# A change to a kernel

A Trainium2 kernel in raw Bass. Each change is traced through the code before it is run; then its result is given, and at the end why.

## The inputs

From the reference program:

~~~python
D_MODEL = 1024
BATCH = 1
SEQ = 512
DEPTH = 1
HEAD_DIM = 64
RWKV_HEADS = 16
RWKV_DIM = RWKV_HEADS * HEAD_DIM
DECAY_LORA = 64
AAA_LORA = 64
GATE_LORA = 160
GN_EPS = HEAD_DIM * 1e-5
RWKV_IN = 3 * RWKV_DIM + DECAY_LORA + AAA_LORA + GATE_LORA
DIL_GROUPS = ((128, 1), (512, 4), (2048, 16))
HEADS_PER_GROUP = 4
ATTN_HEADS = 3 * HEADS_PER_GROUP
ATTN_DIM = ATTN_HEADS * HEAD_DIM
ATTN_OUT_DIM = HEADS_PER_GROUP * HEAD_DIM
IN_SPLITS = (RWKV_DIM, RWKV_DIM, RWKV_DIM, DECAY_LORA, AAA_LORA, GATE_LORA,
             ATTN_DIM, ATTN_DIM, ATTN_DIM, D_MODEL, D_MODEL)
N_IN = RWKV_IN + 3 * ATTN_DIM + 2 * D_MODEL
MEM_LEN = 256
XATTN_HEADS = 4
XATTN_HEAD_DIM = D_MODEL // XATTN_HEADS
FFN_DIM = 4 * D_MODEL
NORM_EPS = 1e-6
DEPTH_2 = 2
F_WIDTH = D_MODEL
F_GROUP_DIM = 128
F_GROUPS = F_WIDTH // F_GROUP_DIM
RET_HEADS = 4
RET_DK = D_MODEL // RET_HEADS
RET_DV = D_MODEL // RET_HEADS
RET_QK = RET_HEADS * RET_DK
RET_V = RET_HEADS * RET_DV
CHUNK = 128
N_MOD = 6
def setup_inputs(seed=0):
    out = dict(first_inputs(seed))
    for name, value in second_inputs(seed + 1).items():
        if name != "x":
            out[name + "_2"] = value
    return out
def setup_inputs(seed=0):
    import zlib
    import numpy as np
    out = dict(_drawn_inputs(seed))
    spreads = {}
    factors = {'norm_mix_g': 3.945,
     'w2': 3.452,
     'a0': 4.133,
     'k_k': 5.35,
     'k_a': 3.173,
     'gn_w': 8.0,
     'gn_b': 8.0,
     'norm_x_g': 8.0,
     'norm_mem_g': 8.0,
     'norm_ffn_g': 3.089,
     'norm1_g_2': 7.319,
     'norm2_g_2': 6.045,
     'conv_b_2': 6.457,
     'final_g_2': 2.843}
    for name, (base, spread) in spreads.items():
        noise = np.random.default_rng([zlib.crc32(name.encode()), seed]).standard_normal(out[name].shape)
        drawn = base * np.exp(spread * noise) if base else spread * noise
        out[name] = __import__('jax').numpy.asarray(drawn.astype(out[name].dtype))
    for name, factor in factors.items():
        out[name] = (out[name] * factor).astype(out[name].dtype)
    return out
~~~

## The kernel

This version passes the check below. Parts that the changes do not touch are left out, as marked.

~~~python
import itertools
from contextlib import ExitStack
import numpy as np
import concourse.bass as bass
from concourse import mybir
P = 128
F32 = mybir.dt.float32
F32R = mybir.dt.float32r
ALU = mybir.AluOpType
ACT = mybir.ActivationFunctionType
AX_X = mybir.AxisListType.X
D = 1024
S = 512
# ... lines 14 to 18 left out
PAIRS = 8
# ... lines 20 to 134 left out
            self.tiles[t]["bank"] = BANKS - 1
# ... lines 136 to 168 left out
        p.tiles[t]["bank"] = j % (BANKS - 1)
# ... lines 170 to 182 left out
        p.tiles[t]["bank"] = 3 * j
    for j, t in enumerate(range(*p.stages["x_q"])):
        p.tiles[t]["bank"] = (2, 1, 0, 3)[j % 4]
    p.split("n_ffn", "A1", 8, "x_q")
    before = "x_out"
# ... lines 188 to 191 left out
        before = f"down{c}"
# ... lines 193 to 206 left out
        before = f"ret_out{l}"
# ... lines 208 to 214 left out
def build_program(nc, plan, ap, out):
# ... lines 216 to 230 left out
    with ctx:
# ... lines 232 to 234 left out
        def sem(name):
            if name not in sems:
                sems[name] = ctx.enter_context(nc.semaphore(name))
            return sems[name]
# ... lines 239 to 260 left out
        psum = ctx.enter_context(nc.psum_tensor("bank", [P, 8, 512], F32))
# ... lines 262 to 415 left out
        spare = small[:, 4 * ADA - 1:4 * ADA]
        half_k_a, rest_k_a = small[:, 0:KT], small[:, KT:2 * KT]
        def shifts_of(l, i):
            return mods[:, ADA * l + 24 * i:ADA * l + 24 * i + KT]
        ADA_SPAN, ADA_LATE = 2 * FF1 - KT, 2
        def ada_units(i):
            return range(2 * ADA * i // ADA_SPAN, 2 * ADA * (i + 1) // ADA_SPAN)
        block = ctx.enter_context(nc.Block())
        def bank_of(t):
            return tiles[t]["bank"]
        def evacuated(eng, t):
            eng.wait_ge(sem(f"bank_free{bank_of(t)}"), tiles[t]["use"])
        def all_evacuated(eng, stage):
            for t in tiles[stages[stage][1] - 1]["on"].values():
                evacuated(eng, t)
        def unit_free(eng, u):
            signal, value = UNIT_FREE[u]
            eng.wait_ge(sem(signal), value)
        NOW = list(range(stages["qk1"][0], stages["v1"][1])), list(range(stages["lora"][0], stages["rkv0"][1]))
        SLOTS = [(8, 8, 0), (8, 8, 0), (8, 8, 8), (8, 8, 8), (4, 4, 0), (8, 4, 0), (4, 8, 0), (8, 8, 0)]
        def att_width(it):
            return ((it % TC + 1) * 2 + min(it % TC + 1, 2)) * P
        def turned_banks(it):
            return [(b, 512 * i, min(512, 2 * att_width(it) - 512 * i)) for i, b in enumerate((4, 5, 6, 0, 1))
                    if 512 * i < 2 * att_width(it)]
        def slot_pieces(it, part):
            n = sum(sum(x) for x in SLOTS[:it]) + sum(SLOTS[it][:part])
            return range(n, n + SLOTS[it][part])
        def slot_tiles(it, part):
            ts = NOW[0] + NOW[1]
            return [ts[n // KT] for n in slot_pieces(it, part) if n % KT == KT - 1]
        def units_until(end):
            at = {}
            for j, t in enumerate(NOW[0] + NOW[1]):
                for i, (u, _, _) in enumerate(tiles[t]["blocks"]):
                    at[u] = KT * j + i
            return max([min(at)] + [u + RING for u in at if at[u] <= end])
        assert sum(map(sum, SLOTS)) == KT * (len(NOW[0]) + len(NOW[1])) and sum(map(sum, SLOTS[:TC])) == KT * len(NOW[0])
        def tile_done(eng, t):
            eng.wait_ge(sem("tile_done"), t + 1)
        VALUE_UNITS = [b[0] for b in tiles[stages["mem_v"][0]]["blocks"][::2]] + [
            b[0] for b in tiles[stages["mem_v"][0] + 2]["blocks"][::2]]
        FOURIER_TILES = [t for l in range(LAYERS) for t in plan.gates[f"fourier_out{l}"][1]]
        SUM_UNITS, DIFFERENCE_UNITS = [], {}
        for l in range(LAYERS):
            for p in range(KT // 2):
                u, v = (tiles[plan.folded[l][what, p]]["blocks"][0][0] for what in ("even", "odd"))
                DIFFERENCE_UNITS[v] = len(SUM_UNITS)
                SUM_UNITS.append(u)
            SUM_UNITS += [tiles[t]["blocks"][0][0] for t in plan.gates[f"fourier_out{l}"][1]]
        BY_VECTOR = [VALUE_UNITS[3], VALUE_UNITS[6], tiles[stages["x_q"][0] + 1]["blocks"][0][0]]
        GATE_UNITS = [tiles[plan.gates[f"fourier_out{l}"][0][KT - 1]]["blocks"][0][0] for l in range(LAYERS)]
        OPENING_GATES = [tiles[plan.gates[f"fourier_out{l}"][0][5]]["blocks"][0][0] for l in range(LAYERS)]
        MIDDLE_UNITS = [tiles[plan.folded[l]["middle"]]["blocks"][0][0] for l in range(LAYERS)]
        def middle_columns(x):
            return x.rearrange("p (k f) -> p k f", f=P)[:, :, 0:KT]
        def low_made(eng, u):
            if u in BY_VECTOR:
                eng.wait_ge(sem("w_low_vector"), BY_VECTOR.index(u) + 1)
            else:
                eng.wait_ge(sem("w_low"), u + 1 - sum(1 for v in BY_VECTOR if v <= u))
        def weights_of(u):
            if u in SUM_UNITS:
                return W_SUMS[:, SUM_UNITS.index(u) % 2, :]
            if u in DIFFERENCE_UNITS:
                return W_DIFFERENCES[DIFFERENCE_UNITS[u] % 2]
            return w_raw[:, u % RAWS, :]
        STEPS = [("aB", "v"), ("bM", "v"), ("X0", "a"), ("P1", "v"), ("kM", "v"), ("D1", "v"), ("tV", "a"),
                 ("P2", "v"), ("X1", "a"), ("zz", "a"), ("D2", "v"), ("X2", "a"), ("P3", "v"), ("D3", "v"),
                 ("tK", "a"), ("P4", "v"), ("X3", "a"), ("D4", "v"), ("Z", "a"), ("X4", "a"), ("P5", "v"),
                 ("tA", "a"), ("D5", "v"), ("tB", "a"), ("X5", "a"), ("TAX", "a"), ("N", "v"), ("RM", "v"),
                 ("scan", "v"), ("Y", "a")]
        STEP_AT, EMPTIED = [], {}
        for p in range(PAIRS):
            for name, e in STEPS:
                if name != "zz" or p + 1 < PAIRS:
                    EMPTIED[name, p] = e, 1 + sum(1 for key in STEP_AT if EMPTIED[key][0] == e)
                    STEP_AT.append((name, p))
        STEP_NO = {key: n for n, key in enumerate(STEP_AT)}
        def emptied(eng, name, p):
# ... lines 496 to 504 stand in the diff
            return slot_of(name, p)[:, :, 0:4 * w].rearrange("p b (d s) -> p b d s", s=w)
        def by_token(x):
            return x.rearrange("p d h s -> p h d s")
        def by_head(x):
            return x.rearrange("p (d r) s -> p r d s", r=2)
        HALVES = slice(0, CH), slice(CH, P)
        def state(c):
            return SC_[:, c, :] if c > 1 else NP_[:, 0, :]
        def by_chunk(a):
            return a.rearrange("p (c t) -> p c t", t=CH)
        SIDE = [(n, 0) for n in ("zw", "za", "kb")]
        for p in range(PAIRS + 1):
            for n, q in (("bo", p), ("ty", p - 1), ("ks", p + 1), ("zg", p - 1), ("kb", p + 1)):
                if 0 <= q < PAIRS:
                    SIDE.append((n, q))
        SIDE_AT = {}
        for n, key in enumerate(SIDE):
            SIDE_AT[key] = n
        def side_free(eng, name, p):
            if SIDE_AT[name, p]:
                eng.wait_ge(sem("side_emptied"), SIDE_AT[name, p])
        def side_made(eng, name, p):
            eng.wait_ge(sem("side_made"), sum(1 for n, _ in SIDE[:SIDE_AT[name, p] + 1] if n != "kb"))
        def rsqrt(n):
            return stats[:, n % 2, :]
        def beside(p):
            if p + 2 < PAIRS:
                return list(range(*stages[f"rkv{p + 2}"]))
            t = stages["gate_a"][0] + 4 * (p + 2 - PAIRS)
            return list(range(t, t + 4))
        NORMS = ["mix", "mem", "x", "ffn", "final", "n2_0", "n1_1", "n2_1", "out"]
        CLOSED = {"final": f"down{len(chunks_of(FF1)) - 1}"}
        for l in range(LAYERS):
            CLOSED[f"n2_{l}"] = f"out{l}"
            CLOSED["out" if l == LAYERS - 1 else f"n1_{l + 1}"] = f"ff_out{l}_{len(chunks_of(FF2)) - 1}"
        FULL = KT - TAIL
        def squares_before(name):
            return sum(FULL + 2 * TAIL if n in CLOSED else KT for n in NORMS[:NORMS.index(name)])
        def half_square(name, j, h):
            return squares_before(name) + FULL + TAIL * h + j - FULL
        def half_tile(name, j):
            return TAIL * list(CLOSED).index(name) + j - FULL
        LATE_AT, STAT_AT, CAST_AT = (1, 3, 5), 7, (0, 2, KT - 1)
        def half_cols(h):
            return slice(W2 * h, W2 * (h + 1))
        def late_at(name):
            return (1, 3, 4) if name == "out" else LATE_AT
        def stat_at(name):
            return 6 if name == "out" else STAT_AT
        def split_source(q, cols):
            if conv[q][3] == slice(0, S):
                return tmp[:, q % 2, cols]
            return normalised_half(q)
        def raw_free(eng, u):
            if u in SUM_UNITS:
                eng.wait_ge(sem("w_summed"), SUM_UNITS.index(u) + 1)
            elif u in DIFFERENCE_UNITS:
                eng.wait_ge(sem("w_summed"), DIFFERENCE_UNITS[u] + 1)
            else:
                low_made(eng, u)
        def normalised_half(q):
            for l in range(LAYERS):
                if 0 <= q - splits[f"n1_{l}"][0] < KT:
                    return FIRST_HALF[:, q - splits[f"n1_{l}"][0], 0:W2]
                if 0 <= q - splits[f"n1_{l}"][1] + KT < KT:
                    return SECOND_HALF[:, q - splits[f"n1_{l}"][1] + KT, 0:W2]
            return banks[5 + q % 2][:, 0:W2]
        def half_bank(h):
            return banks[7 if h else 4]
        def half_requests(name):
            t = stages[CLOSED[name]][1] - 1
            n = TC if name == "final" else TC // 2
            return [(t, n, spare_slots(name)), (t, n, 3)] if name != "out" else [(t, n, 0)] * 2
        def spare_slots(name):
            t0, t1 = stages[CLOSED[name]][0] + FULL, stages[CLOSED[name]][1] - 1
            return RING - 1 - tiles[t1]["blocks"][-1][0] + tiles[t0]["blocks"][0][0]
        REQUESTS = [(None, TC)]
        REQUESTS += [(stages["rkv0"][1] - 1, 2 * TC, 3)]
        for p in range(PAIRS):
            last = stages[f"rkv{p + 1}"][1] - 1 if p + 1 < PAIRS else stages["gate_a"][0] + 3
# ... lines 585 to 676 left out
        def _(pe):
            seen = {"low": 0, "weights": 0, "folded": 0, "spectrum": 0}
            def tile(t, first_conv, n=S, only=None, half=None, norm=None, scaled=True, inside=None):
# ... lines 680 to 685 left out
                late = KT if conv[first_conv][3] == half_cols(0) and half != 0 else 0
                src = acts[T["src"]] if scaled else acts["A2"]
                dst = banks[bank_of(t)]
                for i, (u, col, k) in enumerate(T["blocks"]):
# ... lines 690 to 696 left out
                    made = first_conv + late + k + 1
# ... lines 698 to 1000 left out
            def start_group(name, p):
                n = STEP_NO[name, p] - 2
# ... lines 1003 to 1005 left out
            def to_tokens(name, p, lhs, rhs, w=CH):
# ... lines 1007 to 1012 left out
                mm.then_inc(sem("rw_made"), 1)
            def to_heads(name, p, *terms, w=CH):
# ... lines 1015 to 1021 left out
                mm.then_inc(sem("rw_made"), 1)
            def turned(name, p, src):
# ... lines 1024 to 1026 left out
                mm.then_inc(sem("rw_made"), 1)
            def turned_a(p):
# ... lines 1029 to 1033 left out
                mm.then_inc(sem("rw_made"), 1)
            def next_rates(p):
# ... lines 1036 to 1039 left out
                mm.then_inc(sem("rw_made"), 1)
            def values_inside(o, p):
# ... lines 1042 to 1050 left out
                mm.then_inc(sem("rw_inside"), 1)
            def values_of_states(o, p):
                for d in range(NC // 2):
                    for h, from_rows in enumerate(HALVES):
                        for r in range(2):
                            c = 2 * d + r
                            if c:
                                mm = nc.tensor.matmul(o[HALVES[r ^ h], h, CH * d:CH * (d + 1)], ARs[p % 2][from_rows, c, 1, :],
                                                      state(c)[from_rows], start=False, stop=True, skip_group_check=True)
                mm.then_inc(sem("rw_made"), 1)
# ... lines 1061 to 1125 left out
            def removals(p):
                pe.wait_ge(sem("rw_a"), p + 1)
                pe.wait_ge(sem("rw_b"), p + 1)
                to_tokens("aB", p, lambda rows, c: ARs[p % 2][rows, c, 0, :], lambda rows, c: BK[rows, c, :])
            for p in range(PAIRS):
# ... lines 1131 to 1134 left out
                more = p + 1 < PAIRS
                def ahead_side(name):
                    if more:
# ... lines 1138 to 1152 left out
                def scan_step(b, c):
# ... lines 1154 to 1158 left out
                    mm.then_inc(sem("rw_made" if c == NC - 2 else "rw_stepped"), 1)
# ... lines 1160 to 1165 left out
                emptied(pe, "aB", p)
# ... lines 1167 to 1169 left out
                emptied(pe, "aB", p)
# ... lines 1171 to 1173 left out
                to_tokens("kM", p, lambda rows, c: KK_[rows, c, :], lambda rows, c: AR[rows, c, :, :], P)
                raised(1)
                pieces(1)
                turned("tV", p, V)
                pieces(1)
                emptied(pe, "D1", p)
                below(2)
                pieces(1)
                emptied(pe, "D1", p)
                solved(1)
                if more:
                    next_rates(p)
                else:
                    pieces(1)
                raised(2)
                pieces(2)
                emptied(pe, "D2", p)
                solved(2)
                emptied(pe, "D2", p)
                below(3)
                side("ty", p - 1)
                pieces(1)
                raised(3)
                turned("tK", p, flat(KK_))
                pieces(1)
                emptied(pe, "D3", p)
                below(4)
                emptied(pe, "D3", p)
                solved(3)
                pieces(2)
                raised(4)
                pe.wait_ge(sem("values_centred"), p + 1)
                emptied(pe, "kM", p)
                to_heads("Z", p, (of(LAK), of(VT_)))
                pieces(1)
                emptied(pe, "D4", p)
                solved(4)
                pieces(1)
                emptied(pe, "D4", p)
                below(5)
                turned_a(p)
                raised(5)
                ahead_side("ks")
                turned("tB", p, flat(BK))
                emptied(pe, "D5", p)
                solved(5)
                if p:
                    side("zg", p - 1)
                else:
                    pieces(1)
                emptied(pe, "X5", p)
                emptied(pe, "tA", p)
                emptied(pe, "Z", p)
                to_tokens("TAX", p, left, lambda rows, c: AZ[rows, c, :, :], P)
                if more:
                    pieces_until(piece[0] + 1, inside=lambda: side("kb", p + 1))
                else:
                    pieces(2)
                emptied(pe, "tK", p)
                emptied(pe, "tB", p)
                emptied(pe, "TAX", p)
                to_heads("N", p, (lambda rows, d, h: RBB[rows, d, 2 * h + 1, :], of(TAZ, CH, P)), (of(KT_), of(VT_)))
                emptied(pe, "tB", p)
                emptied(pe, "TAX", p)
                to_heads("RM", p, (of(TAZ, 0, CH), lambda rows, d, h: RBB[rows, d, 2 * h:2 * h + 2, :]), w=P)
                pieces(2)
                b = start_group("scan", p)
                pe.wait_ge(sem("rw_mcx"), p + 1)
                scan_step(b, 1)
                pieces(1)
                scan_step(b, 2)
                pieces(1)
                scan_step(b, 3)
                pieces(1)
                scan_step(b, 4)
                pieces(1)
                scan_step(b, 5)
                pieces(1)
                scan_step(b, 6)
                y = start_group("Y", p)
# ... lines 1254 to 1263 stand in the diff
            for i in range(3):
                tile(t0 + i, splits["y_attn"][0])
            side("ty", PAIRS - 1)
            tile(t0 + 3, splits["y_attn"][0])
            tile(t0 + 4, splits["y_attn"][0])
            side("zg", PAIRS - 1)
            for t in range(t0 + 5, t1):
                tile(t, splits["y_attn"][0])
            stage("gate_r", "n_mix")
            stage("rwkv_out", "y_rwkv")
            for i, t in enumerate(range(*stages["mix_out"])):
                for k in range(KT):
                    if i == 4 and k == 4:
                        sum_last("mem", M)
                    tile(t, splits["merged"][0], only=k)
                if i == 4:
                    spread(banks[4], M)
            for i, t in enumerate(range(*stages["mem_k"])):
                tile(t, splits["n_mem"][0], M)
                if i == 4:
                    sum_last("x")
                if i == 5:
                    spread(banks[4])
            for t in range(*stages["mem_v"], 2):
                together((t, t + 1), "n_mem")
            def x_query(j):
                tile(stages["x_q"][0] + j, splits["n_x"][0])
            x_out = stages["x_out"][0]
            def x_out_blocks(j, blocks):
                for k in blocks:
                    tile(x_out + j, splits["x_o"][0], only=k)
            def x_query_blocks(j, blocks):
                for k in blocks:
                    tile(stages["x_q"][0] + j, splits["n_x"][0], only=k)
            opening("x_q", "n_x", 2)
            x_query_blocks(2, range(3))
            for hd in range(XH):
                for d in range(2):
                    evacuated(pe, stages["x_q"][0] + 2 * hd + d)
                if hd == 0:
                    all_evacuated(pe, "mem_v")
                else:
                    pe.wait_ge(sem("x_scored"), TC * hd)
                for c in range(TC):
                    for n, (k, (a, b)) in enumerate(itertools.product(range(2), HI_LO)):
                        mm = nc.tensor.matmul(banks[4 + c // 2][:, M * (c % 2):M * (c % 2 + 1)],
                                              XQS[a][:, (2 * hd + k) % 4, c * P:(c + 1) * P], KMS[b][:, 2 * hd + k, :],
                                              start=(n == 0), stop=(n == 5))
                    if c % 2:
                        mm.then_inc(sem("x_raw"), 1)
                if hd == 0:
                    x_query_blocks(2, range(3, KT))
                elif hd + 1 < XH:
                    x_query(2 * hd + 2)
                else:
                    x_out_blocks(0, range(6))
                    x_out_blocks(1, range(1))
                pe.wait_ge(sem("x_p"), hd + 1)
                if hd:
                    pe.wait_ge(sem("tmp_ready"), splits["x_o"][0] + 2 * hd)
                for m in range(2):
                    for c in range(TC):
                        mm = nc.tensor.transpose(banks[6 + m][:, c * P:(c + 1) * P], XP[:, c, m * P:(m + 1) * P], ident)
                mm.then_inc(sem("x_t"), 1)
                if hd + 1 < XH:
                    x_query(2 * hd + 3)
                else:
                    x_out_blocks(1, range(1, 6))
                pe.wait_ge(sem("x_turned_low"), hd + 1)
                for d in range(2):
                    for n, (m, (a, b)) in enumerate(itertools.product(range(2), HI_LO)):
                        mm = nc.tensor.matmul(banks[6 + d][:], VMS[a][:, m, 256 * hd + P * d:256 * hd + P * (d + 1)],
                                              XPTS[b][:, m, :], start=(n == 0), stop=(n == 5))
                mm.then_inc(sem("x_y"), 1)
            x_out_blocks(2, range(6))
            for j in range(3):
                x_out_blocks(j, range(6, KT))
            for t in range(stages["x_out"][0] + 3, stages["x_out"][1]):
                tile(t, splits["x_o"][0])
            def modulation(b):
# ... lines 1344 to 1509 left out
        def _(act):
# ... lines 1511 to 1745 left out
            for p in range(PAIRS):
                more = p + 1 < PAIRS
                if more:
# ... lines 1749 to 1781 left out
                if more:
# ... lines 1783 to 1785 left out
                if more:
# ... lines 1787 to 1794 left out
                if more:
                    decays(p + 1, 0)
                copied("Z", by_head(AZ[:, :, 1, :]), in_columns("Z", p, CH))
                if more:
                    decays(p + 1, 1)
                solved(4)
                if more:
                    key_squares(p + 1)
                copied("tA", AZ[:, :, 0, :], one_bank("tA").rearrange("p (c s) -> p c s", s=CH))
                if more:
# ... lines 1805 to 1811 left out
                if more:
# ... lines 1813 to 1823 left out
                if more:
                    high_products(p + 1)
                made(act, "Y", p)
                y, o = YT.rearrange("p (d h s) -> p d h s", h=2, s=CH), in_columns("Y", p, CH)
# ... lines 1828 to 1830 left out
                emptied(act, "Y", p)
# ... lines 1832 to 2155 left out
        def _(dve):
# ... lines 2157 to 2165 left out
                do(make_op(banks[bank_of(t)]), f"bank_free{bank_of(t)}", tiles[t]["use"])
# ... lines 2167 to 2262 left out
                do(ins, *((f"bank_free{bank_of(t)}", tiles[t]["use"]) if h else ("half_taken", half_tile(name, j) + 1)))
# ... lines 2264 to 2453 left out
            def decayed_a(p):
                dve.wait_ge(sem("rw_w"), 3 * p + 3)
                do(V_.scalar_tensor_tensor(ARs[p % 2][:, :, 0, :], by_chunk(K), -1.0, by_chunk(WX), ALU.mult, ALU.mult), "rw_a")
            def decayed_b(p):
                dve.wait_ge(sem("rw_w"), 3 * p + 2)
                do(V_.scalar_tensor_tensor(BK, by_chunk(A_), 0.5, by_chunk(WI), ALU.mult, ALU.mult), "rw_b")
# ... lines 2460 to 2465 left out
            def chunk_ends(p):
                dve.wait_ge(sem("rw_w"), 3 * p + 1)
                do(V_.tensor_copy(w_ends[:, p % 2, :], by_chunk(W)[:, :, CH - 1]))
# ... lines 2469 to 2496 left out
            def normalise(p):
# ... lines 2498 to 2500 left out
                emptied(dve, "Y", p)
# ... lines 2502 to 2524 left out
            decayed_a(0)
            decayed_b(0)
            decayed_r(0)
            decayed_k(0)
            chunk_ends(0)
            receptances(0)
            for p in range(PAIRS):
                AR = ARs[p % 2]
                more = p + 1 < PAIRS
# ... lines 2534 to 2538 left out
                       "rw_emptied_v")
                triangle = by_token(TRI)
                def below(l):
                    made(dve, f"P{l}", p)
                    do(V_.tensor_tensor(by_head(PX), in_columns(f"P{l}", p, CH), mask(level[:, l, :]), ALU.mult),
                       "rw_emptied_v")
                def raised(l):
                    made(dve, f"D{l}", p)
                    do(V_.tensor_tensor(triangle, triangle, in_columns(f"D{l}", p, CH), ALU.add), "rw_emptied_v")
                w_end = w_ends[:, p % 2, :]
                rm = in_columns("RM", p, P)
                x = by_head(AR[:, :, 1, :])
                def state_map(r, signal="vector_step"):
                    do(V_.tensor_tensor(by_head(MCX[r, :, r]), rm[r, :, :, CH:P], mask(ident_c)[r], ALU.add), signal)
                def scanned(c):
                    last = c == NC - 2
                    if last:
                        made(dve, "scan", p)
                    else:
                        dve.wait_ge(sem("rw_stepped"), p * (NC - 3) + c)
                    do(V_.scalar_tensor_tensor(state(c + 1), slot_of("scan", p)[:, 0, CH * c:CH * (c + 1)],
                                               w_end[:, c:c + 1], NP_[:, c, :], ALU.mult, ALU.add),
                       "rw_emptied_v" if last else "rw_state")
                made(dve, "aB", p)
                do(V_.tensor_tensor(triangle, in_columns("aB", p, CH), mask(level[:, 0, :]), ALU.mult))
                do(V_.tensor_tensor(triangle, triangle, mask(ident_c), ALU.add), "rw_emptied_v")
                low_products(p)
                if p and more:
                    pair_difference(p + 1, 0)
                strictly("bM", LAB)
                inclusive("bM", RBB[:, :, 0:4:2, :])
                if not p:
                    pair_difference(p + 1, 0)
                if p:
                    square_sums(p - 1)
                below(1)
                strictly("kM", LAK)
                inclusive("kM", MRK)
                raised(1)
                if more:
                    pair_mixed(p + 1, 0)
                if p:
                    norm_statistic(p - 1)
                bonus(p)
                below(2)
                if p >= 2:
                    finish(p - 2)
                if not p:
                    low(q_attn + 1)
                centre_values(p)
                raised(2)
                if p:
                    normalise(p - 1)
                    low_gate_weights(p - 1)
                else:
                    low_gate_inputs()
                below(3)
                if p:
                    scale_back(p - 1)
                raised(3)
                if more:
                    running_sums(p + 1)
                below(4)
                if more:
                    sums_before(p + 1)
                    pair_difference(p + 1, 1)
                raised(4)
                if more:
                    pair_mixed(p + 1, 1)
                below(5)
                if more:
                    pair_difference(p + 1, 2)
                raised(5)
                if more:
                    key_statistic(p + 1)
                    scaled_rates(p + 1)
                    pair_mixed(p + 1, 2)
                    rated_keys(p + 1)
                else:
                    finish(p - 1)
# ... lines 2619 to 2625 stand in the diff
                                    ALU.mult), "rw_emptied_v")
                made(dve, "RM", p)
                state_map(HALVES[0])
# ... lines 2629 to 2646 stand in the diff
            t_attn = stages["attn_out"][0]
            def attention_out(j0, j1):
                for j in range(j0, j1):
                    evacuated(dve, stages["gate_a"][0] + j)
                    take_tile(t_attn + j, lambda b: V_.tensor_tensor(MERGED[:, j, :], GATES[:, j, :], b[:], ALU.mult))
            square_sums(PAIRS - 1)
            norm_statistic(PAIRS - 1)
            normalise(PAIRS - 1)
            low_gate_weights(PAIRS - 1)
            attention_out(0, 3)
            scale_back(PAIRS - 1, YSQ)
            attention_out(3, KT)
            dve.wait_ge(sem("ld_y"), 16)
            for j in range(PAIRS):
                if j < PAIRS - 1:
                    do(V_.tensor_copy(tmp[:, (q + j) % 2, :], YB[:, j, :]), "tmp_ready")
                else:
                    finish(PAIRS - 1, YSQ)
                if j:
                    low(q + j - 1)
            low(q + PAIRS - 1)
            def gate():
                i = counts["gates"] = counts.get("gates", -1) + 1
                return gate_buf[:, i % 2, :]
            def gated_pairs(name, first, j0=0, j1=KT):
                for j in range(j0, j1):
                    g = gate()
                    evacuated(dve, plan.gates[name][0][j])
                    dst = MERGED[:, j, :] if first else g
                    take_tile(plan.gates[name][1][j], lambda b: V_.tensor_tensor(dst, g, b[:], ALU.mult))
                    if first:
                        do(V_.memset(spare, 0.0), "gate_used")
                    else:
                        do(V_.tensor_tensor(MERGED[:, j, :], MERGED[:, j, :], g, ALU.add), "gate_used")
                        do(V_.memset(spare, 0.0), "tmp_ready")
            q = splits["merged"][0]
            for j, t in enumerate(range(*stages["rwkv_out"])):
                evacuated(dve, stages["gate_r"][0] + j)
                take_tile(t, lambda b: V_.tensor_tensor(GATES[:, j, :], GATES[:, j, :], b[:], ALU.mult))
                do(V_.tensor_tensor(tmp[:, (q + j) % 2, :], MERGED[:, j, :], GATES[:, j, :], ALU.add), "tmp_ready")
                if j:
                    low(q + j - 1)
            low(q + KT - 1)
            dve.wait_ge(sem("ld_x"), 16)
            for i in range(KT):
                if i == 4:
                    inverse_deviation("mem", M)
                for j in (range(2 * (i - 4), 2 * (i - 4) + 2) if i >= 4 else ()):
                    q = splits["n_mem"][0] + j
                    scaled_by(tmp[:, q % 2, 0:M], MEM[:, j, :], prm("g_mem", j), "tmp_ready", M)
                    if j % 2:
                        low(q - 1)
                        low(q)
                add_to_h(stages["mix_out"][0] + i, i)
                for j in (range(2 * i, 2 * i + 2) if i < 4 else ()):
                    add_squares("mem", j, M)
            def key_low(j):
                take_low(stages["mem_k"][0] + j, KM_LO[:, j, :], KM_HI[:, j, :], M)
            def value_low(i):
                t = stages["mem_v"][0] + i
                cols = slice(tiles[t]["col"], tiles[t]["col"] + S)
                take_low(t, VM_LO[:, tiles[t]["token"], cols], VM_HI[:, tiles[t]["token"], cols])
            def query_low(j):
                take_low(stages["x_q"][0] + j, XQ_LO[:, j % 4, :], XQ_HI[:, j % 4, :], scale=1.0 / 16)
            def beside_norm(j):
                if j == 0:
                    key_low(6)
                    key_low(7)
                elif j == 5:
                    value_low(0)
                    value_low(1)
            for j in range(KT - 1):
                add_squares("x", j)
                if j % 2 or j == KT - 2:
                    key_low(j // 2)
            key_low(4)
            inverse_deviation("x", beside=lambda: key_low(5))
            split_all("n_x", lambda j, d: scaled_by(d, H[:, j, :], prm("g_x", j), "tmp_ready"),
                      weights={1: BY_VECTOR[0], 5: BY_VECTOR[1], 7: BY_VECTOR[2]}, beside=beside_norm)
            value_low(2)
# ... lines 2727 to 2931 left out
                       f"bank_free{bank_of(t)}", tiles[t]["use"])
# ... lines 2933 to 3171 left out
~~~

## The check

Each version is built for the chip and then run in the instruction-level simulator with its race detector on. The run must end, and the outputs must be finite and agree with the reference within bounds. A version can fail by a data race, a semaphore race, a deadlock, NaN or inf, wrong values, a read of memory that it has not written, or a refusal by the build. The simulator fills memory that was never written with NaN and refuses most reads of bytes that still belong to an earlier tile. The race detector takes semaphore waits and drains, with what follows from them, as order. Queue order serves between TensorE's matmuls and transposes, except in the row-tile case below; on another engine it does not order a compute instruction's write after an earlier compute instruction's read, whatever the distance. It also counts as data races, when nothing orders them, two engines on one PSUM bank and 32-partition quadrant, reads included; two matmuls from different row tiles of one tiling mode into one bank and quadrant; and two Pool instructions in which different Q7 cores both read or both write the same 16 partitions, the cores being counted from each operand's start partition. A wait on an engine's compute instruction covers its earlier compute instructions. Most reads of SBUF or PSUM bytes last written under another tensor's name are refused, padding included.

## Change 1, to the kernel above

~~~diff
--- before.py
+++ after.py
@@ -496,9 +496,7 @@
             e, n = EMPTIED[name, p]
             eng.wait_ge(sem("rw_emptied_" + e), n)
         def made(eng, name, p):
-            early = 1 if name == "aB" and p else 0
-            late = 1 if name == "Y" and p + 1 < PAIRS else 0
-            eng.wait_ge(sem("rw_made"), STEP_NO[name, p] + 1 - early + late)
+            eng.wait_ge(sem("rw_made"), STEP_NO[name, p] + 1)
         def slot_of(name, p):
             return psum[:, 3:5, :] if STEP_NO[name, p] % 2 else psum[:, 5:7, :]
         def in_columns(name, p, w):
@@ -1254,10 +1252,10 @@
                 values_inside(y, p)
                 emptied(pe, "RM", p)
                 emptied(pe, "scan", p)
+                pe.wait_ge(sem("rw_inside"), p + 1)
+                values_of_states(y, p)
                 if more:
                     removals(p + 1)
-                pe.wait_ge(sem("rw_inside"), p + 1)
-                values_of_states(y, p)
                 pieces_until(due + 1)
             t0, t1 = stages["attn_out"]
             emptied(pe, "Y", PAIRS - 1)
@@ -2619,7 +2617,6 @@
                 if more:
                     decayed_r(p + 1)
                     unit_keys(p + 1)
-                    decayed_a(p + 1)
                 made(dve, "N", p)
                 do(V_.tensor_tensor(by_head(NP_), in_columns("N", p, CH),
                                     w_end.rearrange("p (d r) -> p r d", r=2).unsqueeze(3).to_broadcast([P, 2, 4, CH]),
@@ -2629,18 +2626,19 @@
                 state_map(HALVES[1], "rw_mcx")
                 scanned(1)
                 do(V_.tensor_tensor(x, x, rm[:, :, :, 0:CH], ALU.add), "rw_emptied_v")
+                scanned(2)
+                if more:
+                    chunk_ends(p + 1)
                 for h in range(2):
-                    scanned(2 + h)
+                    scanned(3 + h)
                     if more:
                         rated_unit_keys(p + 1, slice(S // 2 * h, S // 2 * (h + 1)))
-                scanned(4)
-                if more:
-                    chunk_ends(p + 1)
                 scanned(5)
                 if more:
-                    decayed_b(p + 1)
+                    decayed_a(p + 1)
                 scanned(6)
                 if more:
+                    decayed_b(p + 1)
                     receptances(p + 1)
                     decayed_k(p + 1)
             q = splits["y_rwkv"][0]
~~~

### Trace

**1. Hunks in order.**
- `made`: drops `early`/`late`, so every wait is `STEP_NO + 1` on `rw_made`.
- PE pair tail: `values_of_states(y, p)` with its `rw_inside` wait now precedes `removals(p + 1)`. This touches the aB and Y slots and `rw_a`, `rw_b`.
- DVE: `decayed_a(p + 1)` leaves its place before N.
- DVE: `chunk_ends(p + 1)` moves up behind `scanned(2)`. `rated_unit_keys` halves follow `scanned(3)` and `scanned(4)`. `decayed_a` follows `scanned(5)` and `decayed_b` follows `scanned(6)`.

**2. Do the counts match the new increment order?** STEPS has 30 names, and `zz` is dropped only for p = 7. For p = 0, scan is step 28, Y 29, and aB of pair 1 is 30. PE now raises `rw_made` to 29 at `scan_step(b, 6)`, to 30 at the end of `values_of_states`, and to 31 in `to_tokens("aB", 1, ...)`. The waits are 29, 30 and 31. For p = 3, scan is 118, Y 119 and aB of pair 4 is 120, with increments reaching 119, 120 and 121. For p = 7, 29 steps start at 210; Y is 238, waits 239, and no removals follow. The old offsets swapped exactly Y and the next aB, and both halves of that swap are removed. `values_inside` uses `rw_inside`, so it does not disturb the count.

**3. PSUM slots.** Y (29) is odd, banks 3–4; aB (30) is even, banks 5–6, which scan (28) held. Could aB overwrite scan while DVE reads it? `emptied(pe, "scan", p)` stands before both moved calls, and `scanned(6)` raises `rw_emptied_v` last. aB cannot overtake that read. ACT reads Y from banks 3–4 while PE writes 5–6, so the banks are different. The lines of `start_group` are only partly shown.

**4. Are the states complete for the earlier Y?** `values_of_states` reads `state(1)` to `state(7)` and `ARs[p % 2][.., c, 1, :]`. `state(7)` comes from `scanned(6)`, covered by the scan wait. The `x` update raises the RM count, covered by `emptied(pe, "RM", p)`. Neither depended on removals.

**5. Can PE and DVE lock?** `removals(p + 1)` waits for `rw_a` and `rw_b` at p + 2. DVE reaches `decayed_b(p + 1)` after `scanned(6)`, which needs `made "scan"`, raised before PE reaches removals. `scanned(3)`…`scanned(6)` need scan steps already queued ahead. For p = 0, `decayed_a(1)` waits `rw_w >= 6` and `decayed_b(1)` 5. The old code waited for 6 before N, so ACT could supply it without N, scan or Y. `chunk_ends(1)` wants 4. No cycle appears on the printed lines. Hidden ACT lines before `made(act, "Y", p)` could wait on `rw_a`; that cannot be settled here.

**6. Does `decayed_a` still find K and WX?** It now runs after `rated_unit_keys`. Might that helper overwrite K? Its body is left out, but the opening prints `decayed_a(0)` immediately followed by `decayed_b(0)`, while b reads A_. If the product for pair 0 is made in the omitted lines above, as b requires of A_, K there too survives until `decayed_a(0)`. ACT calls `decays(p + 2, ...)` in pair p + 1 around `copied("Z", ...)`; X0 to Z come after that pair's aB, which waited for `rw_a`. That orders those printed calls after `decayed_a(p + 1)`.

**7. What did `made "Y"` formerly cover?** Formerly Y's increment followed removals, so ACT's Y copy also came after `rw_b`. That cover is gone. The copy writes YT and reads Y's slot. The printed lines show no overlap of YT with K, WX, A_ or BK, though the allocations are left out.

**8. Other writes.** `ARs[(p + 1) % 2][.., 0, :]` and BK are now written later than before, so earlier PE readers are further behind. `chunk_ends` writes `w_ends[:, (p + 1) % 2, :]`, while `scanned` reads parity p. The last old reader of the other parity was the scan of pair p − 1, on the same DVE; its results passed through PE waits long before. Its W source has its own `rw_w` wait.

**9. Next-pair reuse.** N of p + 1 rewrites NP_ and state 1. DVE waits `made "N"` for p + 1, which PE raises after Y(p), and MATMULs complete in program order by the Trainium skill's TensorE page. `emptied` ordinals depend on STEP_AT order, which is unchanged.

**10. Weighing.** The riskiest access is the late `decayed_a(p + 1)` feeding removals; `pe.wait_ge(sem("rw_a"), p + 1)` in `removals` closes it. Counts and slots agree, and only unseen ACT lines leave doubt. The forecast is a pass.

Verdict before the run: it passes the check (chance of passing: 87 in 100).

### Result

The version passed the check. It also gave the right result on a Trainium2 chip.

## Why change 1 passed

A near version failed with a data race:

~~~text
PsumBankConflict: PSUM bank conflict (core 0): DVE READ(bank) and the earlier PE WRITE(bank) both use PSUM bank 5, partitions 0-31, and nothing orders them: the earlier instruction is PE instruction #1479 and engine DVE is only synchronized with PE instructions through #1466.
Prior Instruction I-5877 :  PE Matmult out=[dt.float32@bank_set+2752:[[4096, 64], [1, 64]]] in=[dt.float32@arena2_set+2432:[[8192, 64], [1, 64]], dt.float32@arena2_set+768:[[8192, 64], [1, 64]]] start_tensor_calc=True stop_tensor_calc=True tile_size=(64, 64) tile_position=(0, 0) 
[cut]
~~~

From that version to this one:

~~~diff
--- before.py
+++ after.py
@@ -497,7 +497,5 @@
             eng.wait_ge(sem("rw_emptied_" + e), n)
         def made(eng, name, p):
-            early = 1 if name == "aB" and p else 0
-            late = 1 if name == "Y" and p + 1 < PAIRS else 0
-            eng.wait_ge(sem("rw_made"), STEP_NO[name, p] + 1 - early + late)
+            eng.wait_ge(sem("rw_made"), STEP_NO[name, p] + 1)
         def slot_of(name, p):
             return psum[:, 3:5, :] if STEP_NO[name, p] % 2 else psum[:, 5:7, :]
~~~

The easiest place to break was the link between the moved `removals(p + 1)` and DVE's `made(dve, "aB", p)`. Both groups raise the one counter `rw_made`, so a wait is tied to an increment only by its number. After pair 0's scan the counter is 29. With `values_of_states` first, Y makes it 30 and pair 1's aB makes it 31. The plain `STEP_NO[name, p] + 1` gives 30 for Y (step 29) and 31 for aB (step 30).

The near version kept `- early + late`. Its aB wait was then 30, which Y's increment already satisfies, so DVE could read aB's slot while PE still wrote it. The message fits: DVE reads bank 5 and is ordered only through #1466, not the writer #1479. The write at `bank_set+2752` is 5 × 512 + 192, in bank 5, and aB at step 30 is even, so it takes `psum[:, 5:7, :]`. The message names neither step nor pair, but the repair raises only the aB waits and lowers the Y waits, and a lowered wait cannot remove a data race, so the reader is the one behind the aB wait. Its late Y wait of 31 only overwaited.

The deciding rule, two engines on one PSUM bank and quadrant with nothing ordering them, is in the message; the Trainium skill's PSUM page states the same hazard.

The trace in hindsight. Step 2 decided it: it matched 29, 30 and 31 to the new increment order and saw that the old offsets had to go with the swap. Its recount holds for p = 3 (119, 120, 121) and p = 7 (Y at 238, wait 239).

False: step 10, "only unseen ACT lines leave doubt". Step 6 also rests on the left-out body of `rated_unit_keys` and a guess about A_, and step 7 on left-out allocations. Step 10 ranked the late `decayed_a` riskiest; the near run instead points to the `made` count of step 2.

In the simulator the pass settles step 5's deadlock doubt and shows no race over K, WX or YT. The chip's right result was reported separately.

To carry over. When two producer groups that raise one counting semaphore swap places, recompute every consumer's threshold, and check that offsets written for the old order change with it.
